# A change to a kernel

A Trainium2 kernel in Tile for eight cores. Each change is traced through the code before it is run; then its result is given, and at the end why.

## The inputs

From the reference program:

~~~python
D_MODEL = 1024
BATCH = 1
SEQ = 512
DEPTH = 2
GRID_W = 64
CTX_LEN = 256
EPS = 1e-6
NA_HEADS = 8
NA_HEAD_DIM = 64
NA_WIDTH = NA_HEADS * NA_HEAD_DIM
NA_KH = 8
NA_KW = 16
HG_HEADS = 4
HG_KEY_DIM = 128
HG_VAL_DIM = 128
HG_KEY = HG_HEADS * HG_KEY_DIM
HG_VAL = HG_HEADS * HG_VAL_DIM
HG_CHUNK = 32
D_FF = 2816
CONV_W = 3
N_EVEN = (DEPTH + 1) // 2
N_ODD = DEPTH // 2
EV_SIZES = [NA_WIDTH, NA_WIDTH, NA_WIDTH, HG_KEY, HG_KEY, HG_KEY, HG_VAL, HG_VAL]
EV_IN = sum(EV_SIZES)
EV_SPLITS = [int(s) for s in np.cumsum(EV_SIZES)[:-1]]
EV_MIX = NA_WIDTH + HG_VAL
kernel_name = "hybrid_na_hgrn2_shortconv_dit_block"
_drawn_inputs = setup_float32
def setup_float32(seed: int = 0) -> dict:
    key = jax.random.key(0)
    ks = jax.random.split(key, 24)
    f32 = jnp.float32
    nrm = lambda k, shape, s: jax.random.normal(k, shape, f32) * s
    D = D_MODEL
    return {
        "x": nrm(ks[0], (BATCH, SEQ, D), 1.0),
        "c": nrm(ks[1], (BATCH, D), 1.0),
        "ctx": nrm(ks[2], (BATCH, CTX_LEN, D), 1.0),
        "c_ctx": nrm(ks[3], (D,), 1.0),
        "ada_w": nrm(ks[4], (DEPTH, D, 6 * D), 0.5 * D ** -0.5),
        "ada_b": nrm(ks[5], (DEPTH, 6 * D), 0.02),
        "norm_mix_w": 1.0 + nrm(ks[6], (DEPTH, D), 0.02),
        "norm_ffn_w": 1.0 + nrm(ks[7], (DEPTH, D), 0.02),
        "ev_w_in": nrm(ks[8], (N_EVEN, D, EV_IN), D ** -0.5),
        "ev_w_out": nrm(ks[9], (N_EVEN, EV_MIX, D), EV_MIX ** -0.5),
        "na_rpb": nrm(ks[10], (N_EVEN, NA_HEADS, 2 * NA_KH - 1, 2 * NA_KW - 1), 0.1),
        "hg_lb_logits": nrm(ks[11], (N_EVEN + 1, 2, HG_KEY), 0.1),
        "hg_norm_w": 1.0 + nrm(ks[12], (N_EVEN, HG_VAL), 0.02),
        "od_w_in": nrm(ks[13], (N_ODD, D, 3 * D), D ** -0.5),
        "od_conv_w": nrm(ks[14], (N_ODD, CONV_W, D), CONV_W ** -0.5),
        "od_conv_b": nrm(ks[15], (N_ODD, D), 0.02),
        "od_w_out": nrm(ks[16], (N_ODD, D, D), D ** -0.5),
        "ffn_w_up": nrm(ks[17], (DEPTH, D, 2 * D_FF), D ** -0.5),
        "ffn_conv_w": nrm(ks[18], (DEPTH, CONV_W, D_FF), CONV_W ** -0.5),
        "ffn_conv_b": nrm(ks[19], (DEPTH, D_FF), 0.02),
        "ffn_w_down": nrm(ks[20], (DEPTH, D_FF, D), D_FF ** -0.5),
        "final_norm_w": 1.0 + nrm(ks[21], (D,), 0.02),
    }
def setup_float32(seed=0):
    import zlib
    import numpy as np
    out = dict(_drawn_inputs(seed))
    spreads = {}
    factors = {'ctx': 2.713,
     'norm_mix_w': 4.603,
     'norm_ffn_w': 5.914,
     'na_rpb': 8.0,
     'hg_lb_logits': 8.0,
     'hg_norm_w': 8.0,
     'od_conv_b': 64.0,
     'ffn_conv_b': 8.0,
     'final_norm_w': 7.726}
    for name, (base, spread) in spreads.items():
        noise = np.random.default_rng([zlib.crc32(name.encode()), seed]).standard_normal(out[name].shape)
        drawn = base * np.exp(spread * noise) if base else spread * noise
        out[name] = __import__('jax').numpy.asarray(drawn.astype(out[name].dtype))
    for name, factor in factors.items():
        out[name] = (out[name] * factor).astype(out[name].dtype)
    return out
def setup_inputs():
    return {k: jnp.asarray(v).astype(jnp.bfloat16) for k, v in setup_float32(0).items()}
~~~

## The kernel

This version passes the check below. Parts that the changes do not touch are left out, as marked.

~~~python
import numpy as np
import ml_dtypes
import concourse.bass as bass
from concourse import mybir
BF = mybir.dt.bfloat16
F32 = mybir.dt.float32
I16 = mybir.dt.int16
ACT = mybir.ActivationFunctionType
OP = mybir.AluOpType
AX = mybir.AxisListType
G = [list(range(8))]
EPS = 1e-6
def input_shard_spec():
    return {}
def _consts():
    i = np.arange(128)
    ident = np.eye(128)
    anti = ident[::-1]
    s, t = i[:, None], i[None, :]
    same = (s // 32) == (t // 32)
    ind = np.zeros((128, 4))
    ind[i, i // 32] = 1
# ... lines 23 to 31 left out
    for d in range(2):
        le = (s <= t) if d == 0 else (s >= t)
        lt = (s > t) if d == 0 else (s < t)
        inc = le & same
        suf = lt & same
        m01 = np.full((128, 128), 1.0 if d == 0 else 0.0)
        m10 = np.full((128, 128), 0.0 if d == 0 else 1.0)
        par.append(np.concatenate([inc, suf, lt, m01, m10], 1).astype(np.float64))
    return fixed.astype(ml_dtypes.bfloat16), np.stack(par).astype(ml_dtypes.bfloat16)
def kernel(tc, ins, outs):
    nc = tc.nc
    out = outs[0]
    fixed_np, par_np = _consts()
    fixed_d = nc.inline_tensor(fixed_np, name="cfixed")
    par_d = nc.inline_tensor(par_np, name="cpar")
    pid = nc.partition_id()
    par = pid % 2
    head = pid // 2
    e4 = par * 4
    from contextlib import ExitStack
    es = ExitStack()
    with es:
        P = es.enter_context(tc.sbuf_pool(name="sb", bufs=1))
        PS = es.enter_context(tc.psum_pool(name="ps", bufs=8))
        DR = es.enter_context(tc.tile_pool(name="dr", bufs=1, space=bass.MemoryType.DRAM))
        es.enter_context(tc.manual_schedule(engines={mybir.EngineType.PE, mybir.EngineType.SP, mybir.EngineType.DVE, mybir.EngineType.Activation}))
        epst = P.tile([128, 1], F32, name="epst")
        nc.vector.memset(epst[:], EPS)
        def rsqrt(dst, src, n):
            nc.scalar.activation(out=dst, in_=src, func=ACT.Ln, bias=epst[0:dst.shape[0]], scale=1.0 / n)
            nc.scalar.activation(out=dst, in_=dst, func=ACT.Exp, scale=-0.5)
        def after(later, earlier):
            tc.add_manual_dep(later.ins, earlier.ins.name,
                              mybir.DependencyInfo(mybir.DependencyClass.Sync, mybir.DependencyReason.DATA), reason="weight stream order")
        def bank(dt=F32):
            n = 512 if dt == F32 else 1024
            return PS.tile([128, n], dt, tag="b", name="bk")
        fz = P.tile([128, 512], BF, name="fz")
        nc.vector.memset(fz[:], 0.5)
        def keep_warm(n, rhs=None, lhs=None):
            b = bank()
            rhs = fz[:] if rhs is None else rhs
            lhs = fz[:, 0:128] if lhs is None else lhs
            for _ in range(n):
                nc.tensor.matmul(out=b[:, 0:rhs.shape[-1]], lhsT=lhs, rhs=rhs, start=True, stop=True)
        keep_warm(9)
        cin = P.tile([128, 2, 8], BF, name="cin")
        nc.scalar.dma_start(out=cin[:, 0], in_=ins["c"].rearrange("b (p k) -> (b p) k", k=8))
        nc.sync.dma_start(out=cin[:, 1], in_=ins["c_ctx"].rearrange("(p k) -> p k", k=8))
        def table(name, dep=None):
            t = nc.scalar.preload_act_table_set(name)
            if dep is not None:
                after(t, dep)
            return t
        SIG, LNX, GEL, EXT = "sigmoid_and_others", "natural_log_exp_and_others", "gelu_and_others", "exp_and_others"
        table(SIG)
        aw = [ins["ada_w"][l].rearrange("(p k) n -> p k n", k=8) for l in range(2)]
        cst = P.tile([128, 516], BF, name="cst")
        nc.sync.dma_start(out=cst[:], in_=fixed_d[:, :])
        ident, anti, ones = cst[:, 0:128], cst[:, 128:256], cst[:, 256:384]
        ind, cmask = cst[:, 384:388], cst[:, 388:516].rearrange("p (j c) -> p j c", j=4)
        xt = P.tile([128, 6, 1024], BF, name="xt", tag="W0")
        def load_x(i):
            nc.sync.dma_start(out=xt[:, i:i + 2], in_=(ins["ctx"][0] if i == 4 else ins["x"][0, 128 * i:128 * i + 256]).rearrange("(i p) n -> p i n", p=128))
        load_x(4)
        load_x(0)
        adaA = P.tile([128, 8, 256], BF, name="adaA", tag="adaA")
        nc.sync.dma_start(out=adaA[:], in_=aw[0][:, :, bass.ds(pid * 256, 256)])
        vr1 = P.tile([128, 128], BF, name="vr1")
        nc.sync.dma_start(out=vr1[0:96], in_=ins["ada_b"].rearrange("l (r p) -> (l r) p", p=128))
        load_x(2)
        nc.sync.dma_start(out=vr1[96:112], in_=ins["norm_mix_w"].rearrange("l (r p) -> (l r) p", p=128))
        nc.sync.dma_start(out=vr1[112:128], in_=ins["norm_ffn_w"].rearrange("l (r p) -> (l r) p", p=128))
        lbl = P.tile([128, 2, 128], BF, name="lbl")
        lbv = ins["hg_lb_logits"].rearrange("a d n -> a (d n)")
        for a in range(2):
            nc.sync.dma_start(out=lbl[:, a], in_=lbv[a, bass.ds(par * 512 + head * 128, 128)].partition_broadcast(128))
        vr2 = P.tile([16, 128], BF, name="vr2")
        cvr = P.tile([8, 352], BF, name="cvr")
        rp = P.tile([1, 512], BF, name="rp")
        nc.gpsimd.memset(rp[:], 0.0)
        scr = DR.tile([1, 512], BF, name="scr")
        rt = P.tile([128, 8, 48], BF, name="rt")
        cpar = P.tile([128, 640], BF, name="cpar")
        sg = P.tile([128, 2, 8], F32, name="sg")
        sgi = nc.scalar.activation(out=sg[:], in_=cin[:], func=ACT.Sigmoid)
        sc = P.tile([128, 8, 2, 2], BF, name="sc")
        scv = sc[:].rearrange("p k a h -> p a k h")
        nc.vector.tensor_tensor(out=sg[:], in0=sg[:], in1=cin[:], op=OP.mult)
        nc.vector.tensor_copy(out=scv[:, :, :, 0], in_=sg[:])
        nc.vector.tensor_tensor(out=scv[:, :, :, 1], in0=sg[:], in1=scv[:, :, :, 0], op=OP.subtract)
        def ag(dst, src, name):
            with tc.collective(replica_groups=G, shared_outs=[dst], sems=1) as cc:
                (s,) = cc.sems
                cc.remote_dma_broadcast_einops(dst, src, remote_sem=s, repeat="R p f -> S p R f")
                cc.wait_inc(s, 16, acquire=[dst])
        def a2a(dst, src):
            with tc.collective(replica_groups=G, shared_outs=[dst], sems=1) as cc:
                (s,) = cc.sems
                cc.remote_dma_broadcast_einops(dst, src, remote_sem=s, rearrange="R P S F -> S P R F")
                cc.wait_inc(s, 16, acquire=[dst])
        vT = P.tile([128, 2, 128], F32, name="vT")
        def vecs(i, vr, n):
            b = bank(BF)
            nc.tensor.transpose(out=b[:, 0:n], in_=vr[:], identity=ident[0:n, 0:n])
            nc.vector.tensor_copy(out=vT[:, i, 0:n], in_=b[:, 0:n])
        cv = P.tile([128, 3, 8], F32, name="cv")
        adab = vT[:, 0, 0:96]
        nmw = vT[:, 0, 96:112].rearrange("p (l m) -> p l m", l=2)
        nfw = vT[:, 0, 112:128].rearrange("p (l m) -> p l m", l=2)
        fnw, hnw = vT[:, 1, 0:8], vT[:, 1, 8:12]
        odc = vT[:, 1, 12:16]
        fcw = cv[:, :, 0:6].rearrange("p j (l t) -> p l j t", l=2)
        fcb = cv[:, :, 6:8].rearrange("p j l -> p l j")
        def vec(name, n=8):
            return P.tile([128, n], F32, name=name)
        ss = P.tile([128, 6], F32, name="ss")
        rs = P.tile([128, 6], F32, name="rs")
        junk = P.tile([128, 1024], BF, name="junk", tag="hg0")
        junk2 = P.tile([128, 1024], BF, name="junk2", tag="hg1")
        table(LNX, sgi)
        dg = P.tile([128, 6, 128], BF, name="dg")
        def squares(i):
            nc.scalar.activation(out=junk[:], in_=xt[:, i], func=ACT.Square, accum_out=ss[:, i:i + 1])
            nc.vector.scalar_tensor_tensor(out=junk2[:], in0=xt[:, i + 1], scalar=1.0, in1=xt[:, i + 1], op0=OP.mult, op1=OP.mult, accum_out=ss[:, i + 1:i + 2])
            rsqrt(rs[:, i:i + 2], ss[:, i:i + 2], 1024)
        def diags(i):
            for ii in (i, i + 1):
                nc.vector.tensor_scalar(out=dg[:, ii], in0=ident, scalar1=rs[:, ii:ii + 1], scalar2=None, op0=OP.mult)
        squares(4)
        squares(0)
        diags(4)
        diags(0)
        keep_warm(4)
        keep_warm(8, xt[:, 4, 0:512])
        b = bank()
        for i in range(2):
            for k in range(8):
                nc.tensor.matmul(out=b[:, 4 * i:4 * i + 4], lhsT=adaA[:, k, 128 * i:128 * i + 128], rhs=sc[:, k].rearrange("p a h -> p (a h)"), start=(k == 0), stop=(k == 7))
        ma = P.tile([128, 4], F32, name="ma")
        mai = nc.vector.tensor_reduce(out=ma[:], in_=b[:, 0:8].rearrange("p (a h) -> p a h", h=2), axis=AX.X, op=OP.add)
        MA = P.tile([128, 8, 4], F32, name="MA")
        ag(MA[:], ma[:], "MA")
        cb4 = [bank() for _ in range(4)]
        for m in range(8):
            for i in range(2):
                o = 256 * (m // 4) + 128 * i
                nc.tensor.matmul(out=cb4[m % 4][:, o:o + 128], lhsT=xt[:, 4 + i, 128 * m:128 * m + 128], rhs=dg[:, 4 + i], start=True, stop=True)
        squares(2)
        vecs(0, vr1, 128)
        wi = P.tile([128, 8, 640], BF, name="wi", tag="wi")
        wiv = ins["ev_w_in"][0].rearrange("(k p) n -> p k n", p=128)
        for dst, n, off in ((384, 128, head * 128 + par * 512 + 2048), (512, 128, head * 128 + 3072),
                            (256, 128, head * 128 + 1536), (0, 64, pid * 64), (64, 64, pid * 64 + 512),
# ... lines 186 to 196 left out
        hnwS = P.tile([128, 1], BF, name="hnwS")
# ... lines 198 to 201 left out
        adaB0 = P.tile([128, 8, 512], BF, name="adaB0", tag="adaB0")
# ... lines 203 to 206 left out
        adaB1 = P.tile([128, 8, 768], BF, name="adaB1", tag="T0")
        nc.sync.dma_start(out=adaB1[:], in_=aw[1][:, :, bass.ds(pid * 768, 768)])
        xo = P.tile([128, 512], BF, name="xo")
        nc.sync.dma_start(out=xo[:], in_=ins["x"][0, bass.ds(head * 128, 128), bass.ds(par * 512, 512)])
        wo = P.tile([128, 8, 512], BF, name="wo", tag="wo")
        nc.sync.dma_start(out=wo[:], in_=ins["ev_w_out"][0].rearrange("(k p) n -> p k n", p=128)[:, :, bass.ds(par * 512, 512)])
        wu, wd = [None, None], [[None] * 3, [None] * 3]
        def load_up(l, h, gate=None):
            if h == 0:
                wu[l] = P.tile([128, 8, 704], BF, name=f"wu{l}", tag=("U0" if l == 0 else "T0"))
            v = ins["ffn_w_up"][l].rearrange("(k p) n -> p k n", p=128)
            d = nc.sync.dma_start(out=wu[l][:, :, 352 * h:352 * h + 352], in_=v[:, :, bass.ds(pid * 352 + 2816 * h, 352)])
            if gate is not None:
                after(d, gate)
        def load_down(l, j, gate=None):
            v = ins["ffn_w_down"][l].rearrange("(r q) n -> q r n", q=352)
            n = (128, 128, 96)[j]
            t = P.tile([128, 8, 512], BF, name=f"wd{l}{j}", tag=(("W0", "W1", "wi"), ("W2", "wo", "wd12"))[l][j])
            d = nc.sync.dma_start(out=t[0:n], in_=v[128 * j:128 * j + n, :, bass.ds(par * 512, 512)])
            if gate is not None:
                after(d, gate)
            wd[l][j] = t
        def load_odin(g, gate=None):
            ov = ins["od_w_in"][0].rearrange("(k p) (g n) -> p k g n", p=128, g=3)
            d = nc.sync.dma_start(out=wod[:, :, 128 * g:128 * g + 128], in_=ov[:, :, g, bass.ds(pid * 128, 128)])
            if gate is not None:
                after(d, gate)
        def load_odout():
            w = P.tile([128, 8, 512], BF, name="woo", tag="adaB0")
            nc.sync.dma_start(out=w[:], in_=ins["od_w_out"][0].rearrange("(k p) n -> p k n", p=128)[:, :, bass.ds(par * 512, 512)])
            return w
        SA = P.tile([128, 2, 16], F32, name="SA")
        MAv = MA[:].rearrange("p r (i a) -> p a r i", i=2)
        A0 = P.tile([128, 2, 8], F32, name="A0")
# ... lines 241 to 245 left out
        hT = P.tile([128, 8, 768], BF, name="hT", tag="W2")
        def evac_h(on_act, dst, src, A, Sh, m):
            if on_act:
                return nc.scalar.activation(out=dst, in_=src, func=ACT.Identity, bias=Sh[:, m:m + 1], scale=A[:, m:m + 1])
            else:
                return nc.vector.tensor_scalar(out=dst, in0=src, scalar1=A[:, m:m + 1], scalar2=Sh[:, m:m + 1], op0=OP.mult, op1=OP.add)
        def evac_c(m):
            o = 256 * (m // 4)
            evac_h(m % 2 == 0, hT[:, m, 512:768], cb4[m % 4][:, o:o + 256], Ac, Sc, m)
        diags(2)
        bx, lev = [], []
        for m in (0, 4, 1, 5, 2, 6, 3, 7):
            evac_c(m)
        keep_warm(2)
        for m in range(8):
            bx.append(bank())
# ... lines 262 to 278 left out
        lb = P.tile([128, 2, 128], F32, name="lb")
        nc.vector.tensor_tensor(out=lb[:, 0], in0=lbl[:, 0], in1=lbl[:, 1], op=OP.subtract)
        lb2 = P.tile([128, 128], F32, name="lb2")
        nc.scalar.activation(out=lb2[:], in_=lb[:, 0], func=ACT.Sigmoid, scale=-1.0)
        lb1 = lb2[:].unsqueeze(1).to_broadcast([128, 6, 128])
        sgn = P.tile([128, 6, 128], F32, name="sgn", tag="wod")
        sgq = P.tile([128, 4, 128], F32, name="sgq", tag="gs")
        kk = P.tile([128, 6, 128], F32, name="kk", tag="tg")
        lf = P.tile([128, 6, 128], BF, name="lf")
        qs = P.tile([128, 4, 128], BF, name="qs")
        vv = P.tile([128, 6, 128], BF, name="vv")
        kb = P.tile([128, 6, 128], BF, name="kb")
# ... lines 291 to 300 left out
        with tc.issue_after(tl.ins):
            nc.scalar.activation(out=lf[:, 0:4], in_=kk[:, 0:4], func=ACT.Ln, scale=-1.0, bias=1.0)
            llf = nc.scalar.activation(out=lf[:, 4:6], in_=kk[:, 4:6], func=ACT.Ln, scale=-1.0, bias=1.0)
        nc.gpsimd.tensor_copy(out=kb[:], in_=kk[:])
        hnwF = P.tile([128, 1], F32, name="hnwF")
        nc.gpsimd.tensor_scalar(out=hnwF[64:128], in0=hnwS[64:128], scalar1=0.5, scalar2=None, op0=OP.mult)
        nc.vector.tensor_copy(out=vv[:, 0:4].rearrange("p i n -> p (i n)"), in_=vk[:])
        with tc.issue_after(lkk.ins):
            vecs(1, vr2, 16)
            b = bank(BF)
            for j, n in ((0, 128), (1, 128), (2, 96)):
                nc.tensor.transpose(out=b[0:n, 8 * j:8 * j + 8], in_=cvr[:, 128 * j:128 * j + n], identity=ident[0:8, 0:8])
            nc.gpsimd.memset(cv[96:128, 2], 0.0)
            nc.vector.tensor_copy(out=cv[:, 0:2].rearrange("p j a -> p (j a)"), in_=b[:, 0:16])
            nc.vector.tensor_copy(out=cv[0:96, 2], in_=b[0:96, 16:24])
        bias = P.tile([128, 4, 8, 32], BF, name="bias")
        for j, eo in enumerate((16, 8, 8, 0)):
            nc.gpsimd.tensor_tensor(out=bias[:, j], in0=rt[:, :, eo:eo + 32], in1=cmask[:, j].unsqueeze(1).to_broadcast([128, 8, 32]), op=OP.add)
        lfx = lf[:, 0:4].rearrange("p i n -> p (i n)")
        flat = lambda t: t.rearrange("p i n -> p (i n)")
        b2, bc, b1 = bank(), bank(), bank()
        nc.tensor.matmul(out=b2[:], lhsT=tsuf, rhs=lfx, start=True, stop=True)
# ... lines 323 to 330 left out
        def lat_qk(k0, k1):
            for k in range(k0, k1):
                nc.tensor.matmul(out=pa[:], lhsT=wi[:, k, 0:128], rhs=hT[:, k, 0:512], start=(k == 0), stop=(k == 7))
        lat_qk(0, 3)
        E1 = P.tile([128, 4, 128], BF, name="E1")
        E1n = P.tile([128, 4, 128], BF, name="E1n")
        E2 = P.tile([128, 6, 128], BF, name="E2")
        D = P.tile([128, 16], F32, name="D")
        qe = P.tile([128, 4, 128], BF, name="qe")
        ke = P.tile([128, 4, 128], BF, name="ke")
        kd = P.tile([128, 6, 128], BF, name="kd")
# ... lines 342 to 349 left out
        S = P.tile([128, 16, 128], BF, name="S", tag="adaA")
        U = P.tile([128, 16, 128], F32, name="U", tag="W0")
# ... lines 352 to 359 left out
        for i in range(2):
            nc.tensor.matmul(out=b[:, 0:128], lhsT=kd[:, 4 + i], rhs=vv[:, 4 + i], start=(i == 0), stop=(i == 1))
        u4 = lambda i: ubs[i][:].rearrange("p (t n) -> p t n", t=4)
        nc.scalar.copy(out=Uv[:, 0], in_=u4(0))
        nc.vector.tensor_copy(out=Uv[:, 1], in_=u4(1))
# ... lines 365 to 372 left out
        qT = P.tile([64, 4, 8, 16], BF, name="qT")
        kT = P.tile([64, 768], BF, name="kT")
        vTt = P.tile([64, 768], BF, name="vTt")
        sendO = P.tile([128, 4, 2, 128], BF, name="sendO", tag="sd1")
# ... lines 377 to 381 left out
        def chain(j):
            ca = par * (15 - 2 * j) + j
            cb = par * (15 - 2 * (j + 1)) + j + 1
            nc.vector.scalar_tensor_tensor(out=S[:, bass.ds(cb, 1)].rearrange("p a n -> p (a n)"),
                                           in0=S[:, bass.ds(ca, 1)].rearrange("p a n -> p (a n)"),
                                           scalar=D[:, bass.ds(ca, 1)],
                                           in1=U[:, bass.ds(ca, 1)].rearrange("p a n -> p (a n)"), op0=OP.mult, op1=OP.add)
# ... lines 389 to 392 left out
        qkT = P.tile([128, 1024], BF, name="qkT")
# ... lines 394 to 401 left out
        def logits(j):
            lg = bank()
            qj = qT[:, j].rearrange("p r c -> p (r c)")
            nc.tensor.matmul(out=lg[:, 0:256].rearrange("p (r c) -> p r c", r=8), lhsT=qj, rhs=kTr[:, :, W0[j]:W0[j] + 32], start=True, stop=False, skip_group_check=True)
            nc.tensor.matmul(out=lg[:, 256:512], lhsT=qj, rhs=kT[:, 512:768], start=False, stop=False, skip_group_check=True)
            nc.tensor.matmul(out=lg[:, 0:256], lhsT=anti, rhs=bias[:, j].rearrange("p r c -> p (r c)"), start=False, stop=True, skip_group_check=True)
            lgs.append(lg)
        prs, dgs, nms, sms = [], [], [], []
        def row_max(j):
            nms.append(P.tile([128, 1], F32, name=f"nm{j}"))
            nc.vector.tensor_reduce(out=nms[j][:], in_=lgs[j][:], axis=AX.X, op=OP.max, negate=True)
        def row_exp(j):
            sms.append(P.tile([128, 1], F32, name=f"sm{j}"))
            prs.append(P.tile([128, 512], BF, name=f"pr{j}"))
            nc.scalar.activation(out=prs[j][:], in_=lgs[j][:], func=ACT.Exp, bias=nms[j][:], accum_out=sms[j][:])
        def row_norm(j):
            nc.vector.reciprocal(out=sms[j][:], in_=sms[j][:])
            dgs.append(P.tile([128, 128], BF, name=f"dj{j}"))
            nc.vector.tensor_scalar(out=dgs[j][:], in0=ident, scalar1=sms[j][:], scalar2=None, op0=OP.mult)
        vw = P.tile([128, 10, 64], BF, name="vw")
        sendA = P.tile([64, 4, 2, 128], BF, name="sendA", tag="sd0")
        def apply_v(j):
            pt = bank()
            for i in range(4):
                nc.tensor.matmul(out=pt[:, 128 * i:128 * i + 128], lhsT=prs[j][:, 128 * i:128 * i + 128], rhs=dgs[j][:], start=True, stop=True)
            prT = P.tile([128, 512], BF, name=f"prT{j}", tag=f"prT{j}")
            nc.scalar.copy(out=prT[:], in_=pt[:, 0:512])
            return prT
        def apply_v2(j, prT):
            o = 128 * (j % 2)
            for i in range(4):
                vi = 2 * j + i if i < 2 else 6 + i
                nc.tensor.matmul(out=pao[j // 2][0:64, o:o + 128], lhsT=vw[:, vi], rhs=prT[:, 128 * i:128 * i + 128], start=(i == 0), stop=(i == 3))
        def send_a(j):
            nc.vector.tensor_copy(
                out=sendA[0:64, :, 0].rearrange("p g (r c) -> p g r c", r=2)[:, :, :, 16 * j:16 * j + 16],
                in_=pao[j // 2][0:64, 128 * (j % 2):128 * (j % 2) + 128].rearrange("p (g r c) -> p g r c", g=4, r=2))
# ... lines 439 to 448 left out
        th = P.tile([128, 512], F32, name="th", tag="gs")
        nc.scalar.activation(out=th[64:128], in_=pb[64:128], func=ACT.Tanh, scale=0.5)
        vcp = P.tile([64, 8, 128], BF, name="vcp")
        for j in range(4):
            nc.gpsimd.tensor_copy(out=vcp[:, 2 * j:2 * j + 2].rearrange("p a (r c) -> p (a r) c", r=4), in_=vTr[:, :, W0[j]:W0[j] + 32])
        for j in range(4):
            row_norm(j)
            chain(7 + j)
        att = P.tile([128, 4, 128], BF, name="att")
        nc.gpsimd.memset(att[:], 0.0)
        b = bank()
        for i in range(4):
# ... lines 461 to 463 left out
        gx = P.tile([128, 512], F32, name="gx", tag="fg")
# ... lines 465 to 467 left out
        def ada2(i0, i1):
            for i in range(i0, i1):
                w = adaB0[:, :, 128 * i:128 * i + 128] if i < 4 else adaB1[:, :, 128 * i - 512:128 * i - 384]
                for k in range(8):
                    nc.tensor.matmul(out=ab[:, 2 * i:2 * i + 2], lhsT=w[:, k], rhs=sc[:, k, 0], start=(k == 0), stop=(k == 7))
# ... lines 473 to 483 left out
        mb = P.tile([128, 10], F32, name="mb")
        mbi = nc.vector.tensor_reduce(out=mb[:], in_=ab[:, 0:20].rearrange("p (a h) -> p a h", h=2), axis=AX.X, op=OP.add)
        nc.vector.scalar_tensor_tensor(out=gx[64:128], in0=th[64:128], scalar=1.0, in1=pb[64:128], op0=OP.add, op1=OP.mult)
        sendG = P.tile([128, 4, 2, 128], BF, name="sendG", tag="sd2")
# ... lines 488 to 508 left out
        wod = P.tile([128, 8, 384], BF, name="wod", tag="wod")
# ... lines 510 to 514 left out
        x1 = P.tile([128, 4, 128], F32, name="x1", tag="xr", bufs=2)
        b = bank(BF)
        for m in range(4):
            nc.tensor.transpose(out=b[:, 128 * m:128 * m + 128], in_=xo[:, 128 * m:128 * m + 128], identity=ident)
        nc.scalar.copy(out=x1[:].rearrange("p m t -> p (m t)"), in_=b[:, 0:512])
        MB = P.tile([128, 8, 10], F32, name="MB")
        recvG = P.tile([128, 8, 128], BF, name="recvG", tag="rc2")
        recvO = P.tile([128, 8, 128], BF, name="recvO", tag="rc1")
        recvA = P.tile([64, 8, 128], BF, name="recvA", tag="rc0")
        flat_ge = lambda t: t[:].rearrange("p g e f -> p (g e) f")
        with tc.collective(replica_groups=G, shared_outs=[MB[:], recvG[64:128], recvO[:], recvA[:]], sems=4) as cc:
            cc.remote_dma_broadcast_einops(MB[:], mb[:], remote_sem=cc.sems[0], repeat="R p f -> S p R f")
# ... lines 527 to 531 left out
        def a2a_many(dsts, srcs):
            with tc.collective(replica_groups=G, shared_outs=[d[:] for d in dsts], sems=len(dsts)) as cc:
                for i in range(len(dsts) + 1):
                    if i < len(dsts):
                        a = dsts[i].shape[0]
                        cc.remote_dma_broadcast_einops(dsts[i][:], flat_ge(srcs[i])[0:a], remote_sem=cc.sems[i], rearrange="R P S F -> S P R F")
                    if i > 0:
                        cc.wait_inc(cc.sems[i - 1], 16, acquire=[dsts[i - 1][:]])
        mod_ = P.tile([128, 4, 24], F32, name="mod")
        mod = mod_[:].rearrange("p a b -> p (a b)")
        nc.gpsimd.tensor_tensor(out=mod[:, 0:32].rearrange("p (r i) -> p r i", i=4), in0=MB[:, :, 0:4], in1=adab[:, 16:48].rearrange("p (r i) -> p r i", i=4), op=OP.add)
        nc.gpsimd.tensor_tensor(out=mod[:, 32:80].rearrange("p (r i) -> p r i", i=6), in0=MB[:, :, 4:10], in1=adab[:, 48:96].rearrange("p (r i) -> p r i", i=6), op=OP.add)
        shl = P.tile([128, 3, 8, 2], BF, name="shl")
        nc.gpsimd.tensor_copy(out=shl[:, :, :, 0], in_=mod_[:, 0:3, 8:16])
        nc.gpsimd.tensor_tensor(out=shl[:, :, :, 1], in0=mod_[:, 0:3, 8:16], in1=shl[:, :, :, 0], op=OP.subtract)
        scf = P.tile([128, 3, 8], F32, name="scf")
        nc.gpsimd.tensor_scalar(out=scf[:], in0=mod_[:, 0:3, 16:24], scalar1=1.0, scalar2=None, op0=OP.add)
        for i, w in enumerate((nfw[:, 0], nmw[:, 1], nfw[:, 1])):
            nc.gpsimd.tensor_tensor(out=scf[:, i], in0=scf[:, i], in1=w, op=OP.mult)
        own = P.tile([128, 8, 4], F32, name="own")
        nc.gpsimd.tensor_copy(out=own[:, 0:4], in_=mod_[:, :, bass.ds(e4, 4)])
        nc.gpsimd.tensor_copy(out=own[:, 4:7], in_=scf[:, :, bass.ds(e4, 4)])
        nc.gpsimd.tensor_copy(out=own[:, 7], in_=fnw[:, bass.ds(e4, 4)])
        ga = P.tile([128, 4, 4], F32, name="ga")
        nc.gpsimd.tensor_tensor(out=ga[:], in0=own[:, 0:4], in1=own[:, 4:8], op=OP.mult)
        ga_m, ga_f = (ga[:, 0], ga[:, 2]), (ga[:, 1], ga[:, 3])
        gate_m, gate_f = (own[:, 0], own[:, 2]), (own[:, 1], own[:, 3])
        A_f0, A_1, A_f1, A_fin = (own[:, 4 + i] for i in range(4))
        def shift_bias(i, tiles, name):
            b = bank()
            n = len(tiles)
            def part(n0, n1):
                for t in range(n0, n1):
                    w = tiles[t]
                    nn = w(0).shape[-1]
                    for k in range(8):
                        nc.tensor.matmul(out=b[0:nn, 2 * t:2 * t + 2], lhsT=w(k), rhs=shl[:, i, k], start=(k == 0), stop=(k == 7))
            def finish():
                r = vec(name, n)
                bv = b[:, 0:2 * n].rearrange("p (a h) -> p a h", h=2)
                if n == 3:
                    nc.vector.tensor_reduce(out=r[:], in_=bv, axis=AX.X, op=OP.add)
                else:
                    nc.gpsimd.memset(r[:], 0.0)
                    nc.vector.tensor_reduce(out=r[0:96], in_=bv[0:96], axis=AX.X, op=OP.add)
                    for t in (0, 3):
                        nc.vector.tensor_reduce(out=r[96:128, t:t + 2], in_=bv[96:128, t:t + 2], axis=AX.X, op=OP.add)
                return r
            return part, finish
        NJ = (128, 128, 96)
        OFF = (0, 128, 256, 352, 480, 608)
        def up_bias(l):
            part, fin = shift_bias(0 if l == 0 else 2, [(lambda k, i=i: wu[l][:, k, OFF[i]:OFF[i] + NJ[i % 3]]) for i in range(6)], f"ub{l}")
            return part, lambda: up_bias2(l, fin())
        def up_bias2(l, r):
            cbias = vec(f"cb{l}", 3)
# ... lines 588 to 592 left out
            for j in range(3):
                ap_ = P.tile([128, 514], BF, name=f"ap{l}{j}", tag=f"ap{l}{j}")
# ... lines 595 to 598 left out
        def scaled(xin, A):
            xa = P.tile([128, 4, 128], F32, name="xa", tag="xa")
            for m in range(4):
                nc.scalar.mul(xa[:, m], xin[:, m], A[:, m:m + 1])
            return xa
        gsh = P.tile([128, 4, 128], BF, name="gsh")
# ... lines 605 to 607 left out
        os_ = P.tile([128, 4, 128], F32, name="os", tag="tg")
        osq = P.tile([128, 4, 128], BF, name="osq")
        orr = P.tile([128, 4, 128], F32, name="orr", tag="fg")
        yh = P.tile([128, 4, 128], BF, name="yh")
        apk = P.tile([128, 4, 128], BF, name="apk", tag="apk")
# ... lines 613 to 615 left out
        for h in hv:
            osi = nc.vector.tensor_tensor(out=os_[:, h], in0=rO[:, h, 0], in1=rO[:, h, 1], op=OP.add)
        nc.vector.tensor_copy(out=apk[0:64], in_=rA[:, :, 0])
        nc.vector.tensor_copy(out=apk[64:128], in_=rA[:, :, 1])
        for h in hv:
            nc.scalar.activation(out=osq[:, h], in_=os_[:, h], func=ACT.Square)
        keep_warm(10)
        ub0p, ub0 = up_bias(0)
        ub0p(0, 2)
# ... lines 625 to 634 left out
        for h in hv:
            nc.vector.tensor_tensor(out=yh[:, h], in0=os_[:, h], in1=orr[:, h], op=OP.mult)
        xa1 = scaled(x1, A_f0)
        diag = P.tile([128, 6, 128], BF, name="diag")
        diago = P.tile([128, 3, 128], BF, name="diago")
# ... lines 640 to 644 left out
        def f0_loads(g):
            load_down(0, 0, g)
            load_down(0, 1)
            load_down(0, 2)
        def od_loads(g):
            load_up(1, 1, g)
            late.append(load_odout())
        def f1_loads(g):
            load_down(1, 0, g)
            load_down(1, 1)
            load_down(1, 2)
        def residual(kt, lhs, gate, gA, xin, xa, name, seq, grp, hook=None):
            xo_ = P.tile([128, 4, 128], F32, name=name, tag="xr", bufs=2)
            hb = P.tile([128, 4, 128], BF, name=name + "h", tag="nh")
            sq = P.tile([128, 4, 128], BF, name=name + "q", tag="nsq")
            pm = [bank() for _ in range(4)]
            n = len(kt)
            for step in seq:
                if callable(step):
                    step()
                    continue
                m, c = step
                for k in range(c * grp, c * grp + grp):
                    nc.tensor.matmul(out=pm[m][:, 0:128], lhsT=lhs(k, m), rhs=kt[k], start=(k == 0), stop=(k == n - 1))
                if c * grp + grp == n:
                    evs = [(hb, gA, xa), (xo_, gate, xin)]
                    if hook is not None and m == 3:
                        evs.reverse()
                    for o_, g_, x_ in evs:
                        nc.vector.scalar_tensor_tensor(out=o_[:, m], in0=pm[m][:, 0:128], scalar=g_[:, m:m + 1], in1=x_[:, m], op0=OP.mult, op1=OP.add)
                    nc.scalar.activation(out=sq[:, m], in_=xo_[:, m], func=ACT.Square)
                    if hook is not None:
                        hook(m, hb)
            return xo_, hb, sq
        rs_inst, lsd = [], []
        def gather(hb, sq, name, on_gather, first, fill=None):
            sb_ = bank()
            for m in range(4):
                if fill is not None:
                    fill(m)
                if m < 3:
                    nc.tensor.matmul(out=sb_[:, 0:1], lhsT=sq[:, m], rhs=ones[:, 0:1], start=(m == 0), stop=False)
            sl = P.tile([128, 1], F32, name=name + "sl", tag="sl")
            pieces = [P.tile([128, 8, 128], BF, name=f"{name}g{i}", tag=f"hg{i}") for i in range(4)]
            SSg = P.tile([128, 8, 1], F32, name=name + "ss", tag="ssg")
            with tc.collective(replica_groups=G, shared_outs=[p[:] for p in pieces] + [SSg[:]], sems=5) as cc:
                dst = [p[:] for p in pieces] + [SSg[:]]
                src = [hb[:, i] for i in range(4)] + [sl[:]]
                def rhs(i, e):
                    return pieces[i][:].rearrange("p (g e) t -> p e g t", e=2)[:, e]
                for i in range(5):
                    if i == 4:
                        cc.wait_inc(cc.sems[0], 16, acquire=[dst[0]])
                        first(rhs)
                        nc.tensor.matmul(out=sb_[:, 0:1], lhsT=sq[:, 3], rhs=ones[:, 0:1], start=False, stop=True)
                        on_gather(nc.vector.tensor_copy(out=sl[:], in_=sb_[:, 0:1]))
                    cc.remote_dma_broadcast_einops(dst[i], src[i], remote_sem=cc.sems[i], repeat="R p f -> S p R f")
                for i in range(1, 5):
                    cc.wait_inc(cc.sems[i], 16, acquire=[dst[i]])
            r = P.tile([128, 4], F32, name=name + "r", tag="nr")
            sv = SSg[:].rearrange("p (g e) t -> p g (e t)", e=2)
            nc.vector.tensor_tensor(out=r[:], in0=sv[:, :, 0], in1=sv[:, :, 1], op=OP.add)
            nc.scalar.activation(out=r[:], in_=r[:], func=ACT.Ln, bias=epst[:], scale=1.0 / 1024)
            rs_inst.append(nc.scalar.activation(out=r[:], in_=r[:], func=ACT.Exp, scale=-0.5))
            dr_ = P.tile([128, 4, 128], BF, name=name + "d", tag="ndr")
            for g in range(4):
                nc.vector.tensor_scalar(out=dr_[:, g], in0=ident, scalar1=r[:, g:g + 1], scalar2=None, op0=OP.mult)
            def spread():
                b = bank()
                nc.tensor.matmul(out=b[:], lhsT=ones, rhs=dr_[:].rearrange("p g t -> p (g t)"), start=True, stop=True)
                rb = P.tile([128, 512], F32, name=name + "rb", tag="gs")
                nc.scalar.copy(out=rb[:], in_=b[:])
                return rb
            return rhs, spread
        v4 = lambda t: t.rearrange("p (g t) -> p g t", g=4)
        DOWN = [(0, 0), (1, 0), (2, 0), (3, 0), (0, 1), (1, 1), (2, 1), (0, 2), (3, 1), (1, 2), (2, 2), (3, 2)]
        def ffn(l, xin, hb, sq, ub, A, name, on_gather, hook=None, fill=None):
            ups = [bank() for _ in range(6)]
            def mm(i, k, rhs):
                n = NJ[i % 3]
                return nc.tensor.matmul(out=v4(ups[i][0:n]), lhsT=wu[l][:, (k % 2) * 4 + k // 2, OFF[i]:OFF[i] + n], rhs=rhs(k // 2, k % 2), start=(k == 0), stop=(k == 7))
            ubs = []
            def first(rhs):
                ubs.extend(ub())
                for i in range(6):
                    mm(i, 0, rhs)
            rhs, spread = gather(hb, sq, name, on_gather, first, fill)
            r, cbias, aps = ubs
            if l == 0:
                for t in range(3):
                    nc.vector.tensor_scalar(out=diago[:, t], in0=ident, scalar1=odc[:, t:t + 1], scalar2=None, op0=OP.mult)
            table(GEL, rs_inst[-1])
            def tile_(i, k0=2, k1=8):
                for k in range(k0, k1):
                    mm(i, k, rhs)
            ges, sds, kts, cts = [None] * 3, [], [], [None] * 3
            def norm_a(j):
                n = NJ[j]
                nc.vector.tensor_tensor(out=aps[j][0:n, 1:513], in0=ups[j][0:n], in1=rs_[0:n], op=OP.mult)
            def tap(j, t):
                n = NJ[j]
                w = fcw[0:n, l, j, t:t + 1]
                if t == 0:
                    cts[j] = P.tile([128, 512], F32, name=f"{name}ct{j}", tag=("tg", "fg")[j])
                    nc.scalar.mul(cts[j][0:n], aps[j][0:n, 0:512], w)
                else:
                    nc.vector.scalar_tensor_tensor(out=cts[j][0:n], in0=aps[j][0:n, t:t + 512], scalar=w, in1=cts[j][0:n], op0=OP.mult, op1=OP.add)
            def gelu(j, src):
                n = NJ[j]
                ges[j] = P.tile([128, 512], BF, name=f"{name}ge{j}", tag=f"ge{j}")
                return nc.scalar.activation(out=ges[j][0:n], in_=src[0:n], func=ACT.Gelu, bias=cbias[0:n, j:j + 1])
            def conv(j):
                n = NJ[j]
                cb = bank()
                for t in range(3):
                    nc.tensor.matmul(out=cb[0:n], lhsT=diag[0:n, dmap[l, j, t], 0:n], rhs=aps[j][0:n, t:t + 512], start=(t == 0), stop=(t == 2))
                return gelu(j, cb)
            tvs = [None] * 3
            def value(j):
                n = NJ[j]
                tvs[j] = P.tile([128, 512], BF, name=f"{name}tv{j}", tag=f"tv{j}")
                nc.vector.tensor_tensor(out=tvs[j][0:n], in0=ups[3 + j][0:n], in1=rs_[0:n], op=OP.mult)
            def product(j):
                n = NJ[j]
                sd = P.tile([128, 4, 2, 128], BF, name=f"{name}sd{j}", tag=f"sd{j}")
                if n < 128:
                    nc.gpsimd.memset(sd[96:128], 0.0)
                nc.vector.scalar_tensor_tensor(out=sd[0:n, :, 0], in0=v4(tvs[j][0:n]), scalar=r[0:n, 3 + j:4 + j], in1=v4(ges[j][0:n]), op0=OP.add, op1=OP.mult)
                lsd.append(nc.vector.tensor_copy(out=sd[0:n, :, 1], in_=sd[0:n, :, 0]))
                sds.append(sd)
                kts.append(P.tile([128, 8, 128], BF, name=f"{name}rc{j}", tag=f"rc{j}"))
            for i in range(6):
                mm(i, 1, rhs)
            tile_(0, 2, 7)
            rs_ = spread()
            tile_(0, 7, 8)
            norm_a(0)
            tap(0, 0)
            tap(0, 1)
            tile_(1)
            norm_a(1)
            tap(1, 0)
            tap(0, 2)
            gelu(0, cts[0])
            tile_(3)
            value(0)
            tap(1, 1)
            product(0)
            tile_(2)
            norm_a(2)
            tap(1, 2)
            gelu(1, cts[1])
            tile_(4)
            value(1)
            tile_(5, 2, 5)
            gei = conv(2)
            tile_(5, 5, 8)
            product(1)
            value(2)
            product(2)
            a2a_many(kts, sds)
            if l == 0:
                load_up(1, 0, lsd[0])
            table(LNX, gei)
            xa = scaled(xin, A)
            kt = [kts[j][0:NJ[j], q] for j in range(3) for q in range(8)]
            return residual(kt, lambda k, m: wd[l][k // 8][0:NJ[k // 8], k % 8, 128 * m:128 * m + 128], gate_f[l], ga_f[l], xin, xa, name + "x", DOWN, 8, hook)
        x1b, hb, sq = residual([apk[:, i] for i in range(4)] + [yh[:, i] for i in range(4)], lambda k, m: wo[:, k, 128 * m:128 * m + 128], gate_m[0], ga_m[0], x1, xa1, "x1b", [(m, c) for m in range(4) for c in range(2)] + [(m, 2) for m in range(4)] + [(m, 3) for m in range(4)], 2)
        def fill0(m):
            if m < 3:
                keep_warm(1)
            ub0p(2 + m, 3 + m)
        x2, hb, sq = ffn(0, x1b, hb, sq, ub0, A_1, "f0", f0_loads, fill=fill0)
        obp, obf = shift_bias(1, [(lambda k, i=i: wod[:, k, 128 * i:128 * i + 128]) for i in range(3)], "ob")
        obp(0, 3)
        pp = [bank() for _ in range(3)]
        def om(i, k, rhs):
            nc.tensor.matmul(out=v4(pp[i][:]), lhsT=wod[:, (k % 2) * 4 + k // 2, 128 * i:128 * i + 128], rhs=rhs(k // 2, k % 2), start=(k == 0), stop=(k == 7))
        def om_first(rhs):
            for i in (2, 1):
                om(i, 0, rhs)
        rhs, spread = gather(hb, sq, "m1", od_loads, om_first)
        ob = obf()
        woo = late[0]
        om(0, 0, rhs)
        for i in (2, 1, 0):
            om(i, 1, rhs)
        for i in (2, 1, 0):
            for k in range(2, 8):
                if i == 1 and k == 3:
                    rs_ = spread()
                om(i, k, rhs)
        tu = P.tile([128, 512], BF, name="tu", tag="ge0")
        us = P.tile([128, 512], BF, name="us", tag="ge1")
        tcc = P.tile([128, 512], BF, name="tcc", tag="tv0")
        tb = P.tile([128, 512], BF, name="tb", tag="tv1")
        bs = P.tile([128, 512], BF, name="bs", tag="tv2")
        zp = P.tile([128, 514], BF, name="zp")
        nc.gpsimd.memset(zp[:, 0:1], 0.0)
        nc.gpsimd.memset(zp[:, 513:514], 0.0)
        nc.vector.tensor_tensor(out=tu[:], in0=pp[2][:], in1=rs_[:], op=OP.mult)
        nc.scalar.activation(out=us[:], in_=tu[:], func=ACT.Identity, bias=ob[:, 2:3])
        nc.vector.tensor_tensor(out=tcc[:], in0=pp[1][:], in1=rs_[:], op=OP.mult)
        nc.vector.scalar_tensor_tensor(out=zp[:, 1:513], in0=tcc[:], scalar=ob[:, 1:2], in1=us[:], op0=OP.add, op1=OP.mult)
        halves = (slice(0, 256), slice(256, 512))
        for h in halves:
            nc.vector.tensor_tensor(out=tb[:, h], in0=pp[0][:, h], in1=rs_[:, h], op=OP.mult)
            nc.scalar.activation(out=bs[:, h], in_=tb[:, h], func=ACT.Identity, bias=ob[:, 0:1])
        cb = bank()
        for t in range(3):
            nc.tensor.matmul(out=cb[:], lhsT=diago[:, t], rhs=zp[:, t:t + 512], start=(t == 0), stop=(t == 2))
        sd = P.tile([128, 4, 2, 128], BF, name="osd", tag="sd0")
        for i, h in enumerate(halves):
            g2 = slice(2 * i, 2 * i + 2)
            nc.vector.scalar_tensor_tensor(out=sd[:, g2, 0], in0=cb[:, h].rearrange("p (g t) -> p g t", g=2), scalar=odc[:, 3:4], in1=bs[:, h].rearrange("p (g t) -> p g t", g=2), op0=OP.add, op1=OP.mult)
        nc.vector.tensor_copy(out=sd[:, :, 1], in_=sd[:, :, 0])
        ub1p, ub1f = up_bias(1)
        ub1p(0, 6)
        ub1_ = ub1f()
        ub1 = lambda: ub1_
        rc = P.tile([128, 8, 128], BF, name="orc", tag="rc0")
        a2a(rc[:], sd[:].rearrange("p g e f -> p (g e) f"))
        xa2 = scaled(x2, A_f1)
        keep_warm(5)
        x3, hb, sq = residual([rc[:, q] for q in range(8)], lambda k, m: woo[:, k, 128 * m:128 * m + 128], gate_m[1], ga_m[1], x2, xa2, "x3", [(m, 0) for m in range(4)], 8)
        fos = P.tile([128, 4, 128], BF, name="fos")
        def to_tokens(m, hb):
            b = bank(BF)
            nc.tensor.transpose(out=b[:, 0:128], in_=hb[:, m], identity=ident)
            nc.vector.tensor_copy(out=fos[:, m], in_=b[:, 0:128])
        def final_hook(m, hb):
            if m >= 1:
                to_tokens(m - 1, hb)
        x4, hb, sq = ffn(1, x3, hb, sq, ub1, A_fin, "f1", f1_loads, final_hook)
        SF = P.tile([128, 8, 1], F32, name="SF")
        fas = P.tile([128, 8, 512], BF, name="fas", tag="T0")
        to_tokens(3, hb)
        b = bank()
        for m in range(4):
            nc.tensor.matmul(out=b[:, 0:1], lhsT=sq[:, m], rhs=ones[:, 0:1], start=(m == 0), stop=(m == 3))
        sf = P.tile([128, 1], F32, name="sf")
        nc.vector.tensor_copy(out=sf[:], in_=b[:, 0:1])
        with tc.collective(replica_groups=G, shared_outs=[fas[:], SF[:]], sems=5) as cc:
            order = [(fas[:, :, 0:128], fos[:, 0]), (fas[:, :, 128:256], fos[:, 1]), (SF[:], sf[:]), (fas[:, :, 256:384], fos[:, 2]), (fas[:, :, 384:512], fos[:, 3])]
            for i, (d, o) in enumerate(order):
                cc.remote_dma_broadcast_einops(d, o, remote_sem=cc.sems[i], repeat="R p f -> S p R f")
            for i, (d, o) in enumerate(order):
                cc.wait_inc(cc.sems[i], 16, acquire=[d])
        rf = P.tile([128, 4], F32, name="rf")
        SFv = SF[:].rearrange("p (g e) o -> p g (e o)", e=2)
        nc.vector.tensor_tensor(out=rf[:], in0=SFv[:, :, 0], in1=SFv[:, :, 1], op=OP.add)
        rsqrt(rf[:], rf[:], 1024)
        fg_ = P.tile([128, 2, 4, 2, 256], BF, name="fg", tag="U0")
        for h in range(2):
            for g in range(4):
                src = fas[:, 2 * g:2 * g + 2, 256 * h:256 * h + 256]
                if g == 3:
                    nc.scalar.mul(fg_[:, h, g], src, rf[:, g:g + 1])
                else:
                    nc.vector.tensor_scalar(out=fg_[:, h, g], in0=src, scalar1=rf[:, g:g + 1], scalar2=None, op0=OP.mult)
                q = nc.gpsimd if g == 3 else nc.sync
                q.dma_start(out=out[0, 128 * g:128 * g + 128].rearrange("p (e h f) -> p h e f", e=2, h=2)[:, h], in_=fg_[:, h, g])
~~~

## The check

Each version is built for the chip and then run in the instruction-level simulator with its race detector on. The run must end, and the outputs must be finite and agree with the reference within bounds. A version can fail by a data race, a semaphore race, a deadlock, NaN or inf, wrong values, a read of memory that it has not written, or a refusal by the build. The simulator fills memory that was never written with NaN and refuses most reads of bytes that still belong to an earlier tile. Tile gives a tile its slot at its first write; tiles of one tag take their slots in the order in which the code first writes them, while other ready work may be reordered; a deadlock over slots is found when the kernel is built.

## Change 1, to the kernel above

~~~diff
--- before.py
+++ after.py
@@ -110,6 +110,8 @@
         cvr = P.tile([8, 352], BF, name="cvr")
         rp = P.tile([1, 512], BF, name="rp")
         nc.gpsimd.memset(rp[:], 0.0)
+        sd2 = P.tile([128, 4, 2, 128], BF, name="sd2", tag="sdz")
+        nc.gpsimd.memset(sd2[96:128], 0.0)
         scr = DR.tile([1, 512], BF, name="scr")
         rt = P.tile([128, 8, 48], BF, name="rt")
         cpar = P.tile([128, 640], BF, name="cpar")
@@ -766,9 +768,7 @@
                 nc.vector.tensor_tensor(out=tvs[j][0:n], in0=ups[3 + j][0:n], in1=rs_[0:n], op=OP.mult)
             def product(j):
                 n = NJ[j]
-                sd = P.tile([128, 4, 2, 128], BF, name=f"{name}sd{j}", tag=f"sd{j}")
-                if n < 128:
-                    nc.gpsimd.memset(sd[96:128], 0.0)
+                sd = sd2 if j == 2 else P.tile([128, 4, 2, 128], BF, name=f"{name}sd{j}", tag=f"sd{j}")
                 nc.vector.scalar_tensor_tensor(out=sd[0:n, :, 0], in0=v4(tvs[j][0:n]), scalar=r[0:n, 3 + j:4 + j], in1=v4(ges[j][0:n]), op0=OP.add, op1=OP.mult)
                 lsd.append(nc.vector.tensor_copy(out=sd[0:n, :, 1], in_=sd[0:n, :, 0]))
                 sds.append(sd)
@@ -809,7 +809,7 @@
             xa = scaled(xin, A)
             kt = [kts[j][0:NJ[j], q] for j in range(3) for q in range(8)]
             return residual(kt, lambda k, m: wd[l][k // 8][0:NJ[k // 8], k % 8, 128 * m:128 * m + 128], gate_f[l], ga_f[l], xin, xa, name + "x", DOWN, 8, hook)
-        x1b, hb, sq = residual([apk[:, i] for i in range(4)] + [yh[:, i] for i in range(4)], lambda k, m: wo[:, k, 128 * m:128 * m + 128], gate_m[0], ga_m[0], x1, xa1, "x1b", [(m, c) for m in range(4) for c in range(2)] + [(m, 2) for m in range(4)] + [(m, 3) for m in range(4)], 2)
+        x1b, hb, sq = residual([apk[:, i] for i in range(4)] + [yh[:, i] for i in range(4)], lambda k, m: wo[:, k, 128 * m:128 * m + 128], gate_m[0], ga_m[0], x1, xa1, "x1b", [(m, c) for m in range(4) for c in range(2)] + [lambda: keep_warm(1)] + [(m, 2) for m in range(4)] + [(m, 3) for m in range(4)], 2)
         def fill0(m):
             if m < 3:
                 keep_warm(1)
@@ -878,12 +878,12 @@
         x4, hb, sq = ffn(1, x3, hb, sq, ub1, A_fin, "f1", f1_loads, final_hook)
         SF = P.tile([128, 8, 1], F32, name="SF")
         fas = P.tile([128, 8, 512], BF, name="fas", tag="T0")
-        to_tokens(3, hb)
         b = bank()
         for m in range(4):
             nc.tensor.matmul(out=b[:, 0:1], lhsT=sq[:, m], rhs=ones[:, 0:1], start=(m == 0), stop=(m == 3))
         sf = P.tile([128, 1], F32, name="sf")
         nc.vector.tensor_copy(out=sf[:], in_=b[:, 0:1])
+        to_tokens(3, hb)
         with tc.collective(replica_groups=G, shared_outs=[fas[:], SF[:]], sems=5) as cc:
             order = [(fas[:, :, 0:128], fos[:, 0]), (fas[:, :, 128:256], fos[:, 1]), (SF[:], sf[:]), (fas[:, :, 256:384], fos[:, 2]), (fas[:, :, 384:512], fos[:, 3])]
             for i, (d, o) in enumerate(order):
~~~

### Trace

1. The diff, in order.
 - Hunk 1: new tile `sd2`, [128,4,2,128] BF, tag `sdz`, 4·2·128·2 = 2048 bytes per partition. A GpSimd memset zeroes partitions 96 to 127.
 - Hunk 2: `product(j)` uses `sd2` at j = 2 in place of a fresh tile of tag `sd2`, and drops its per-call memset of `sd[96:128]`.
 - Hunk 3: a callable `lambda: keep_warm(1)` enters the `x1b` step list. It takes one PSUM bank and issues one matmul.
 - Hunk 4: `to_tokens(3, hb)` moves below the `sf` copy.

2. Hunk 1, space. `sdz` is new, and tag `sd2` survives through `sendG`, so growth is 2048 bytes. Adding the printed tags (W0 12288, W2 12288, T0 12288, U0 11264, wi 10240, five 8192-byte weight tags, wod 6144, and the rest) gives about 208,200 bytes. With `sdz` that is about 210,200, against about 208 KiB by the Trainium skill's SBUF page. The margin is about 2.6 KiB, but lines are left out, so an exact total cannot be formed. The visible part fits; space remains the open risk.

3. Hunk 1, operand. `nc.gpsimd.memset(sd2[96:128], 0.0)` writes SBUF from GpSimd, starting on a quadrant boundary. PSUM is not involved. The operand is legal, and the removed memset had the same range.

4. Hunk 2, first use. Are all bytes written before they are sent? In `f0`, j = 0 and j = 1 have n = 128 and own tiles. At j = 2, n = 96: `out=sd[0:n, :, 0]` and `out=sd[0:n, :, 1]` fill partitions 0 to 95 for both e. `a2a_many` takes `a = dsts[i].shape[0]` = 128, so `flat_ge(srcs[2])[0:128]` reads all 128. Partitions 96 to 127 hold zeros from the start. The DMA depends on both the memset and the DVE writes through the same tile, so the reads are ordered and initialised.

5. Hunk 2, second use. In `f1` the same bytes 0 to 95 are rewritten. Can that write overtake the `f0` send? Formerly the slot release of tag `sd2` ordered it; now it is a write after read within one tile, which the tracking of tile accesses orders. Also, the data dependence is long: `f1` writes follow `x3`, which follows `x2`, which reads the received `kts` tiles. That reception alone proves peers' sends rather than this core's, so the tracked edge on the source is what closes it. Nothing writes partitions 96 to 127 between, so the zeros persist. On the receiving side `kts[j][0:NJ[j], q]` reads 96 rows only.

6. Hunk 2, slots and names. `sd2` has a single tile in `sdz` with one buffer, so no second tenant can wait on it. `sendG` becomes the only printed tenant of tag `sd2`, which removes a wait. `lsd[0]` still comes from j = 0 of `f0`, so the gate on `load_up(1, 0, lsd[0])` is unchanged.

7. Hunk 3, order. The list is (0,0),(0,1),…,(3,1), the callable, (0,2)…(3,2), then (0,3)…(3,3). `if callable(step)` runs it and continues. All four `pm` banks had their first write in (0,0), (1,0), (2,0), (3,0), before the callable. With grp = 2, m = 0 gets k = 0–3 before and 4–7 after: eight in all, start at 0, stop at 7. The new matmul writes a different bank, so it cannot clear the partial sums' written-bits.

8. Hunk 3, deadlock. Does PE wait on a bank that only later PE work frees? Held at that point: four `pm` and the `ub0` bank begun by `ub0p(0, 2)`, five of eight. Banks from left-out lines 625 to 634 feed `orr`, and their producers precede `residual` on PE, as `yh` is consumed there. Their readers on ACT or DVE do not need the new matmul. Three slots therefore become available, and the warm bank is unread, so it frees on completion. `fz` is written at the top and is still used by `keep_warm(5)` later.

9. Hunk 4. `final_hook` emits tokens 0 to 2; token 3 is still emitted before the collective sending `fos[:, 3]`. PE now does the four `sq` matmuls, then the transpose; DVE copies `sf`, then `fos[:, 3]`. At m = 3, `evs.reverse()` makes `xo_` first and `hb` second, so neither order waits on later work. The local `b` in `to_tokens` does not rebind the outer `b`. Two banks, both evacuated by DVE, pose no slot cycle.

10. Weighing. No certain fault was found. The riskiest new access is the second `product(2)` write to the shared `sd2` while the earlier send may still read it; the tile's tracked write-after-read closes that. The remaining doubt is 2 KiB of space. The forecast is a pass.

Verdict before the run: it passes the check (chance of passing: 83 in 100).

### Result

The version passed the check.

## Why change 1 passed

A near version deadlocked:

~~~text
concourse.bass_interp.DeadlockException: Deadlock detected!
Tile sendG_799 (needed by I-800, InstActivation from kernel.py::491) is waiting for a slot of tag 'sd2' of pool 'sb' (bufs=1); all of that tag's slots are held by sd2_148.
If the tiles on a line above must be live at the same time, raise bufs= for their tag or give some of them another tag.
Core 0, ins I-840, InstTensorCopy from kernel.py::502 deadlocked waiting for instruction I-800, InstActivation from kernel.py::491 to complete in instruction I-840
Core 0, ins I-841, InstTensorCopy from kernel.py::438 deadlocked waiting for instruction I-840, InstTensorCopy from kernel.py::502 to start in instruction I-841
[cut]
~~~

From that version to this one:

~~~diff
--- before.py
+++ after.py
@@ -111,5 +111,5 @@
         rp = P.tile([1, 512], BF, name="rp")
         nc.gpsimd.memset(rp[:], 0.0)
-        sd2 = P.tile([128, 4, 2, 128], BF, name="sd2")
+        sd2 = P.tile([128, 4, 2, 128], BF, name="sd2", tag="sdz")
         nc.gpsimd.memset(sd2[96:128], 0.0)
         scr = DR.tile([1, 512], BF, name="scr")
~~~

The place that could most easily have broken is the pool slot of the new long-lived tile. `sd2` is first written near the top, by `nc.gpsimd.memset(sd2[96:128], 0.0)`, and is last read by the `a2a_many(kts, sds)` of `f1`, so its slot is held for almost the whole kernel.

Without `tag=`, this tile takes its name as tag: its variable and its `name=` are both `sd2`. In the near version that tag was `sd2`, which `sendG = P.tile([128, 4, 2, 128], BF, name="sendG", tag="sd2")` also asks for, from a pool with `bufs=1`. The message names this: `sendG_799`, needed by I-800, waits for a slot of tag 'sd2' held by `sd2_148`. `sd2` cannot be released before its uses in `product(2)`, which come after the exchange that consumes `sendG`. The wait is therefore circular.

The only line that differs is the tile's declaration. With `tag="sdz"` the long-lived tile has a slot of its own, and `sendG` is the only printed tenant of `sd2`. The deciding rule is that tiles of one tag share `bufs` slots, with the tile's name, here `sd2`, as the default tag; the message shows it.

The contents also hold: both `product(2)` calls write partitions 0 to 95 only, so the zeros in 96 to 127 last through both sends. Tile's access tracking orders the second write after the first send.

On a chip. No chip run of this version is shown, and a pass in the simulator leaves that open.

The trace in hindsight. The forecast was right. Step 6 decided it: `sdz` has one tile, and `sendG` keeps `sd2` to itself. One count in step 2 is false: the printed weight tags of 8192 bytes are four (`adaB0`, `wo`, `W1` and `wd12`), not five; the total of about 208,200 bytes is what the printed tiles give with four. 

Step 2 rested on left-out lines: its 208,200 bytes cover the printed tiles only and the exact total could not be formed; the pass settles that space sufficed. Step 8 leaned on lines 625 to 634 for the banks free at the added `keep_warm(1)`; the pass settles that no deadlock over slots arises there. Step 5's reuse of one tile across both calls ran without a reported race.

To carry over. When a per-use tile is hoisted into one tile that lives across the kernel, check its tag, default name included, against every other tile of that pool: with `bufs=1`, a tile of the same tag that is first written after the long-lived tile, and that the long-lived tile's last use must follow, deadlocks.
